# A change to a kernel

A Trainium2 kernel in raw Bass. Each change is traced through the code before it is run; then its result is given, and at the end why.

## The inputs

From the reference program:

~~~python
D_MODEL = 1024
BATCH = 1
SEQ = 512
DEPTH = 1
HEAD_DIM = 64
ATTN_PAIRS = ((128, 1), (512, 4), (2048, 16))
ATTN_GROUPS = 3
ATTN_HEADS_PER_GROUP = 8
ATTN_BLOCK = 64
ROPE_THETA = 10000.0
RET_HEADS = 8
RET_QK_DIM = 64
RET_V_DIM = 128
RET_CHUNK = 128
MOE_GROUPS = 8
MOE_EXPERTS_PER_GROUP = 8
MOE_N_EXPERTS = MOE_GROUPS * MOE_EXPERTS_PER_GROUP
MOE_TOP_K = 2
MOE_HIDDEN = 512
MOE_BLOCK = 128
NORM_EPS = 1e-6
ATTN_W = ATTN_GROUPS * ATTN_HEADS_PER_GROUP * HEAD_DIM
ATTN_OUT_W = ATTN_HEADS_PER_GROUP * HEAD_DIM
RET_QK_W = RET_HEADS * RET_QK_DIM
RET_V_W = RET_HEADS * RET_V_DIM
IN_SPLIT_POINTS = (ATTN_W, 2 * ATTN_W, 3 * ATTN_W,
                   3 * ATTN_W + RET_QK_W, 3 * ATTN_W + 2 * RET_QK_W,
                   3 * ATTN_W + 2 * RET_QK_W + RET_V_W,
                   3 * ATTN_W + 2 * RET_QK_W + 2 * RET_V_W)
IN_W = IN_SPLIT_POINTS[-1] + 2 * D_MODEL
DEPTH_2 = 2
MLSTM_HEADS = 4
MLSTM_QK_DIM = 64
MLSTM_V_DIM = 128
MLSTM_CHUNK = 128
def setup_inputs(seed=0):
    out = dict(first_inputs(seed))
    for name, value in second_inputs(seed + 1).items():
        if name != "x":
            out[name + "_2"] = value
    return out
def setup_inputs(seed=0):
    import zlib
    import numpy as np
    out = dict(_drawn_inputs(seed))
    spreads = {}
    factors = {'b_branch_gate': 2.9, 'moe_b_group': 4.155, 'attn_sinks_2': 4.065}
    for name, (base, spread) in spreads.items():
        noise = np.random.default_rng([zlib.crc32(name.encode()), seed]).standard_normal(out[name].shape)
        drawn = base * np.exp(spread * noise) if base else spread * noise
        out[name] = __import__('jax').numpy.asarray(drawn.astype(out[name].dtype))
    for name, factor in factors.items():
        out[name] = (out[name] * factor).astype(out[name].dtype)
    return out
~~~

## The kernel

This version passes the check below. Parts that the changes do not touch are left out, as marked.

~~~python
from contextlib import ExitStack
import numpy as np
import concourse.bass as bass
from concourse import mybir
F32 = mybir.dt.float32
F32R = mybir.dt.float32r
I32 = mybir.dt.int32
U32 = mybir.dt.uint32
ACT = mybir.ActivationFunctionType
ALU = mybir.AluOpType
AX = mybir.AxisListType
P = 128
D = 1024
S = 512
NT = S // P
KC = D // P
BANK = 512
# ... lines 18 to 21 left out
HEADS = 8
DH = 64
# ... lines 24 to 26 left out
DV = 128
STRIP = (2 * NT - 1) * P
EXPERTS = 64
EGROUPS = 8
PER_GROUP = EXPERTS // EGROUPS
HID = 512
FC = HID // P
ARENA = 17024
CAP = 32
SPILL = 2 * S // CAP - 1
BLOCKS = EXPERTS + SPILL
NO_ROW = 1 << 20
ROUTES = EGROUPS + EXPERTS
LAYERS = 2
MH = 4
CONV = 4
FCONV = 3
W_AK = 2056
W_GATES = 1536
W_AQ = 1544
FF = 2816
FB = FF // P
# ... lines 49 to 55 left out
TABLES = {}
def tables():
    p = np.arange(P)[:, None]
    parts = {"ident": np.eye(P)}
# ... lines 60 to 79 left out
    rel = np.arange(STRIP)[None] - (NT - 1) * P - p
    parts["rel"] = rel * np.ones((P, 1))
    at = 0
# ... lines 83 to 88 left out
class Arena:
    def __init__(self, whole, at=0):
        self.whole, self.at = whole, at
    def __call__(self, *shape):
        n = int(np.prod(shape))
        view = self.whole[:, self.at:self.at + n]
        self.at += n
        assert self.at <= self.whole.shape[1], self.at
        if len(shape) > 1:
            names = "abcd"[:len(shape)]
            view = view.rearrange(f"p ({' '.join(names)}) -> p {' '.join(names)}",
                                  **{x: m for x, m in zip(names, shape)})
        return view
def build(nc, t, const, out):
    ctx = ExitStack()
    with ctx:
        def sb(name, shape, dt=F32):
            return ctx.enter_context(nc.sbuf_tensor(name, shape, dt))
        stage_sems = {}
        def sem(name):
            return ctx.enter_context(nc.semaphore(name))
        stage_done = {me: sem("stage_done_" + me) for me in ("pe", "dve", "act")}
        stage_entered = {me: sem("stage_entered_" + me) for me in ("pe", "dve", "act", "pool")}
        stage_open = sem("stage_open")
        unit_loaded = [sem(f"unit_loaded{i}") for i in range(RING)]
        unit_used = sem("unit_used")
        expert_loaded = [sem(f"expert_loaded{i}") for i in range(6)]
        pair_used = sem("pair_used")
        down_used = sem("down_used")
# ... lines 118 to 124 stand in the diff
        chosen_loaded = [sem(f"chosen_loaded{i}") for i in range(NT)]
        sp_passed = sem("sp_passed")
        rows_sent = sem("rows_sent")
        half_high = sem("half_high")
        half_low = sem("half_low")
        spill_loaded = sem("spill_loaded")
        spill_used = sem("spill_used")
        spill_next = sem("spill_next")
        gates_loaded = sem("gates_loaded")
        out_stored = sem("out_stored")
        table_out = sem("table_out")
        gathered = [sem("gathered0"), sem("gathered1")]
# ... lines 137 to 157 left out
        Z = type("Sems", (), stage_sems)
        with ExitStack() as plain:
            wide = plain.enter_context(nc.sbuf_tensor("wide", [P, 6, UNIT], F32))
        with ExitStack() as plain:
            ring = plain.enter_context(nc.sbuf_tensor("ring", [P, RING, UNIT], F32))
            xn = plain.enter_context(nc.sbuf_tensor("xn", [P, NT, D], F32))
            xnT = plain.enter_context(nc.sbuf_tensor("xnT", [P, KC, S], F32))
            rows = plain.enter_context(nc.sbuf_tensor("rows", [P, 4, D], F32))
            h = plain.enter_context(nc.sbuf_tensor("h", [P, NT, D], F32))
            arena = plain.enter_context(nc.sbuf_tensor("arena", [P, ARENA], F32))
# ... lines 168 to 174 left out
        small = sb("small", [P, 512])
        ps = ctx.enter_context(nc.psum_tensor("ps", [P, 8, BANK], F32))
        def table(name):
            at, n = TABLES[name]
            return cst[:, at:at + n]
        ident = table("ident")
        class Chain:
            def __init__(self, eng, done):
                self.eng, self.done, self.n = eng, done, 0
            def __call__(self, ins):
                self.n += 1
                ins.then_inc(self.done, 1)
                self.eng.wait_ge(self.done, self.n)
        passed = {}
        layer_base = {}
        def next_stage(eng, me, chain=None):
# ... lines 191 to 220 left out
        def high_act(a, q, parts=range(4)):
            if parts[0]:
                pass
            elif current["l"] is None:
                a.wait_ge(unit_loaded[q % 2], 16 * (q // 2 + 1))
                if q >= 2:
                    a.wait_ge(unit_used, q - 1)
            else:
                wait_layer_unit(a, q)
                if q == Q_AKV:
                    a.wait_ge(gates_loaded, current["l"] * 16 + 16)
                a.wait_ge(unit_used, current["l"] * LAYER_UNITS + (U_LAYERS + q - 1))
            for part in parts:
                cols = unit_quarter(q, part)
                nc.scalar.activation(ring_r[:, 2 + q % 2, cols], ring[:, q % 2, cols], ACT.Copy).then_inc(half_high, 1)
        def low_pool(pool, q):
            for part in range(4):
                cols = unit_quarter(q, part)
                pool.wait_ge(half_high, quarter_count(q, part))
                nc.gpsimd.tensor_tensor(ring_r[:, q % 2, cols], ring[:, q % 2, cols], ring_r[:, 2 + q % 2, cols].bitcast(F32),
                                        ALU.subtract).then_inc(half_low, 1)
        def wait_halves(pe, q, part):
            pe.wait_ge(half_low, quarter_count(q, part))
        def halves(q):
            return ring_r[:, 2 + q % 2], ring_r[:, q % 2]
        def chunks_of_unit(q, cols=BANK):
            return [w.rearrange("p (c n) -> p c n", n=cols) for w in halves(q)]
        def passes(xs, ws, weights_left=False):
            pairs = [(xs[0], ws[0]), (xs[1], ws[0]), (xs[0], ws[1])]
            return [(w, x) if weights_left else (x, w) for x, w in pairs]
        def products(bank, xs, ws, weights_left=False, start=True, stop=True):
# ... lines 252 to 256 left out
        def norm_dve(v, link, src, row, dst, squares=None, loaded=None, row_loaded=None):
# ... lines 258 to 288 left out
        def tile_norms_dve(v, link, src, row, dst, row_loaded=None):
# ... lines 290 to 309 left out
        def turn_pe(pe, src, chunks, ready=None, bank0=0, emptied=None, before=0):
            n = 0
            for i in range(NT):
                if ready is not None:
                    pe.wait_ge(ready, i + 1)
                view = src[:, i, :].rearrange("k (p c) -> k c p", c=chunks)
                for c0 in range(0, chunks, 4):
                    if n >= 4:
                        pe.wait_ge(emptied or Z.turned_kept, before + n - 3)
                    for c in range(4):
                        ins = nc.tensor.transpose(ps[:, bank0 + n % 4, c * P:(c + 1) * P], view[:, c0 + c, :], ident)
                    ins.then_inc(Z.turned, 1)
                    n += 1
        def turn_act(a, dst, chunks, bank0=0, before=0):
            n = 0
            for i in range(NT):
                for c0 in range(0, chunks, 4):
                    a.wait_ge(Z.turned, before + n + 1)
                    nc.scalar.activation(dst[:, c0:c0 + 4, i * P:(i + 1) * P],
                                         ps[:, bank0 + n % 4, :].rearrange("p (c k) -> p c k", c=4),
                                         ACT.Copy).then_inc(Z.turned_kept, 1)
                    n += 1
        def turn_low_dve(v, dst, low, bank0=0, in_place=True):
            n = 0
            for i in range(NT):
                for c0 in range(0, dst.shape[1], 4):
                    v.wait_ge(Z.turned_kept, n + 1)
                    if in_place:
                        v.wait_ge(Z.turned, 2 * i + 2)
                    nc.vector.tensor_tensor(low(slice(c0, c0 + 4), i), ps[:, bank0 + n % 4, :].rearrange("p (c k) -> p c k", c=4),
                                            dst[:, c0:c0 + 4, i * P:(i + 1) * P].bitcast(F32), ALU.subtract).then_inc(Z.turned_low, 1)
                    n += 1
# ... lines 342 to 350 left out
        def rope(src, tmp, dst, cos, sin, heads, paired=False):
# ... lines 352 to 390 left out
        def value_heads(kt, n):
            return (X.vr_low, X.vr_high)[n // 4][:, kt, n % 4 * DV:(n % 4 + 1) * DV]
        SHIFTED = [slice(max(0, i * P - HALF), min(S, i * P + HALF)) for i in range(NT + 1)]
# ... lines 394 to 496 left out
        def half_of(n):
            return slice(DH * (n % 2), DH * (n % 2) + DH)
# ... lines 499 to 648 left out
        def mixer_act(a, M):
            if M.leaves is not None:
                left = X.o1 if M.leaves == 1 else X.o2
                a.dma_start(spilled[M.leaves - 1].rearrange("(p i) n -> p i n", i=NT), left).then_inc(Z.spilled_out, 16)
            for what, k in M.steps():
                if what == "chunk":
                    e, c = k
                    kind, u, i, _ = M.job(e)
# ... lines 657 to 666 left out
                elif what == "rot":
                    m = M.entries[k][1]
                    a.wait_ge(Z.turned, m + 1)
                    nc.scalar.activation(M.heads[m // NT][:, :, m % NT * P:(m % NT + 1) * P], ps[:, dense_bank(k), :].rearrange("p (c k) -> p c k", c=4), ACT.Copy,
                                         scale=M.scales[m // NT]).then_inc(Z.turned_kept, 1)
# ... lines 672 to 688 left out
                elif what == "values" and not M.merges and (2 * k + 2) % M.attention.per_tile == 0:
# ... lines 690 to 740 left out
        def log_sigmoid_dve(v, link, x, w, out, done=None):
# ... lines 742 to 759 left out
        class R:
            lay = Arena(arena, 8192)
            w = lay(2, NT, S)
            rel = lay(STRIP)
            strip = lay(2, STRIP)
            assert lay.at == 14976
# ... lines 766 to 882 stand in the diff
                    for n in parts for i in range(NT)]
        class M:
            lay = Arena(arena_r)
            yT = (lay(KC, S), lay(KC, S))
            mT = yT
            at = lay.at
            lay = Arena(arena, at)
            part = lay(NT, BANK)
# ... lines 891 to 979 stand in the diff
                x = dst[:, i, half * BANK:(half + 1) * BANK]
                v.wait_ge(Z.proj_ready, n + 1)
                nc.vector.tensor_tensor(x, x, ps[:, n % 4, :], ALU.add).then_inc(Z.taken_dve, 1)
        normed_rows = nc.dram_tensor("normed_rows", (S, D), F32).ap()
        slot_table = nc.dram_tensor("slot_table", (CAP * BLOCKS, 2), I32).ap()
        expert_rows = nc.dram_tensor("expert_rows", (2 * S, D), F32).ap()
        gates = small[:, 400:400 + 2 * NT].rearrange("p (i k) -> p i k", k=2)
        spill_info = small[:, 408:408 + SPILL + 1].bitcast(I32)
        class G:
            lay = Arena(arena)
            w = lay(KC, ROUTES)
            bias = lay(ROUTES)
# ... lines 992 to 1004 left out
            part = lay(NT, EXPERTS)
            place = lay(NT, EXPERTS)
            count = lay(EXPERTS)
            further = lay(EXPERTS)
            cum = lay(EXPERTS)
            first = lay(EXPERTS)
# ... lines 1011 to 1030 left out
                nc.tensor.matmul(ps[:, 4 + i % 2, (i // 2) * EXPERTS:(i // 2 + 1) * EXPERTS], table("before"), G.either[:, i, :], start=True, stop=(i == 0))
# ... lines 1032 to 1158 left out
        X_BANK, GATE_BANK, UP_BANK, GATE_T_BANK, UP_T_BANK, DOWN_BANK = range(6)
# ... lines 1160 to 1419 left out
        UP_PAIRS = 2
        DOWN_BLOCKS = 4
        HIGH_BLOCKS = 4
# ... lines 1423 to 1477 left out
            def of(name):
                return t[name][bass.ds(l, 1)]
# ... lines 1480 to 1757 left out
                elif what == "values" and (2 * k + 2) % window.per_tile == 0:
# ... lines 1759 to 2091 left out
        UP_BANKS = (4, 7, 5, 6, 0, 1, 2, 3)
        def up_product_pe(pe, n, part):
            j, s_ = divmod(n, 2)
# ... lines 2095 to 2120 left out
        def up_dve(v, link):
            for j in range(FB):
                for s_ in range(2):
                    n = 2 * j + s_
                    bank = ps[:, UP_BANKS[n % 8]]
# ... lines 2126 to 2135 left out
        def up_act(a):
            def newest(n):
                j, s_ = divmod(n, 2)
# ... lines 2139 to 2153 left out
        def down_pe(pe):
            last = (LAYER_UNITS - 1 - Q_DOWN) * DOWN_BLOCKS
            def product(b, i, half):
                _, ws = down_of(b)
# ... lines 2158 to 2184 left out
        def down_split_dve(v):
            for b in range(FB):
                v.wait_ge(Z.act_high, b + 1)
                nc.vector.tensor_tensor(Y.act_low[:, b], Y.act[:, b], Y.act_high[:, b % HIGH_BLOCKS].bitcast(F32),
                                        ALU.subtract).then_inc(Z.act_low, 1)
        STAGES_PER_LAYER = 4
        def layer_loop(eng, me, body):
# ... lines 2192 to 2194 left out
                current["l"] = l
                body(l)
            assert passed[me] == before + STAGES_PER_LAYER
            del layer_base[me]
            current["l"] = None
# ... lines 2200 to 2207 stand in the diff
                return w[:, :, j * BANK:(j + 1) * BANK]
# ... lines 2209 to 2216 stand in the diff
            return us
        block = ctx.enter_context(nc.Block())
        @block.sync
        def _(sp):
            for i in range(NT):
                sp.dma_start(h[:, i, :], t["x"][0, i * P:(i + 1) * P]).then_inc(x_loaded[i], 16)
            sp.dma_start(rows[:, 0], t["norm_mix_w"].partition_broadcast(P)).then_inc(first_row_loaded, 16)
            sp.dma_start(cst[:, :], const[:, 0:KEPT]).then_inc(consts_loaded, 16)
            for u, src in enumerate(first_units()):
                if u >= 2:
                    sp.wait_ge(unit_used, u - 1)
                sp.dma_start(ring[:, u % 2].rearrange("p (c n) -> p c n", n=src.shape[2]), src).then_inc(unit_loaded[u % 2], 16)
# ... lines 2229 to 2234 left out
        def _(pe):
            def nxt():
                next_stage(pe, "pe")
            pe.wait_ge(consts_loaded, 16)
            turn_pe(pe, xn, KC, Z.rows_ready, emptied=Z.turned_low)
            nxt()
            for g in ORDER:
                mixer_pe(pe, mixer_of(g))
                nxt()
            mixer_pe(pe, mixer_ret())
# ... lines 2245 to 2254 stand in the diff
            jobs_pe(pe, tiles_jobs(U_MIXED, M.mT, "dve") + tiles_jobs(U_MIXED + 1, M.mT, "dve"))
            nxt()
            turn_pe(pe, xn, KC, Z.rows_ready)
            nxt()
# ... lines 2259 to 2277 left out
        def _(v):
            link = Chain(v, Z.dve_chain)
            def nxt():
                next_stage(v, "dve", link)
            norm_dve(v, link, h, rows[:, 0], xn, loaded=x_loaded, row_loaded=first_row_loaded)
# ... lines 2283 to 2288 stand in the diff
            mixer_dve(v, link, mixer_ret())
# ... lines 2290 to 2300 stand in the diff
            add_results_dve(v, h)
            nxt()
            v.wait_ge(moe_rows_loaded, 32)
            tile_norms_dve(v, link, h, rows[:, 0], xn)
# ... lines 2305 to 2313 left out
            def layer(l):
# ... lines 2315 to 2323 left out
                finish_dve(v, link, kept_last, rows[:, 3])
# ... lines 2325 to 2327 left out
        def _(pool):
            def nxt():
                next_stage(pool, "pool")
            for units in ((0,), (1, 2, 3), (4, 5, 6), (7, 8, 9), (10, 11, 12, 13)):
# ... lines 2332 to 2340 stand in the diff
            route_pool(pool)
            nxt()
            experts_pool(pool)
            nxt()
# ... lines 2345 to 2347 left out
            def layer(l):
                for units in ((0,), (1, 2, 3, 4, 5), range(6, Q_DOWN + 1), range(Q_DOWN + 1, LAYER_UNITS)):
                    for q in units:
                        low_pool(pool, q)
                    nxt()
            layer_loop(pool, "pool", layer)
        @block.scalar
        def _(a):
            link = Chain(a, Z.act_chain)
            def nxt():
# ... lines 2358 to 2375 stand in the diff
            a.dma_start(h[:, :, :], t["x"][0].rearrange("(i p) d -> p i d", p=P)).then_inc(Z.more_loaded, 16)
            a.dma_start(rows[:, 0], t["norm_moe_w"].partition_broadcast(P)).then_inc(moe_rows_loaded, 16)
            a.dma_start(rows[:, 1], t["norm_final_w"].rearrange("(a n) -> a n", a=1).partition_broadcast(P)).then_inc(moe_rows_loaded, 16)
            turn_act(a, M.mT[0], KC)
            high_act(a, U_MIXED + 1)
# ... lines 2381 to 2383 left out
            tile_roots_act(a, h, xn)
            a.wait_ge(Z.rows_ready, NT)
            a.dma_start(normed_rows.rearrange("(i p) d -> p i d", p=P), xn[:, :, :]).then_inc(normed_stored, 16)
# ... lines 2387 to 2447 left out
~~~

## The check

Each version is built for the chip and then run in the instruction-level simulator with its race detector on. The run must end, and the outputs must be finite and agree with the reference within bounds. A version can fail by a data race, a semaphore race, a deadlock, NaN or inf, wrong values, a read of memory that it has not written, or a refusal by the build. The simulator fills memory that was never written with NaN and refuses most reads of bytes that still belong to an earlier tile. The race detector takes semaphore waits and drains, with what follows from them, as order. Queue order serves between TensorE's matmuls and transposes, except in the row-tile case below; on another engine it does not order a compute instruction's write after an earlier compute instruction's read, whatever the distance. It also counts as data races, when nothing orders them, two engines on one PSUM bank and 32-partition quadrant, reads included; two matmuls from different row tiles of one tiling mode into one bank and quadrant; and two Pool instructions in which different Q7 cores both read or both write the same 16 partitions, the cores being counted from each operand's start partition. A wait on an engine's compute instruction covers its earlier compute instructions. Most reads of SBUF or PSUM bytes last written under another tensor's name are refused, padding included.

## Change 1, to the kernel above

~~~diff
--- before.py
+++ after.py
@@ -118,7 +118,10 @@
         consts_loaded = sem("consts_loaded")
         x_loaded = [sem(f"x_loaded{i}") for i in range(NT)]
         first_row_loaded = sem("first_row_loaded")
-        mixer_rows_loaded = sem("mixer_rows_loaded")
+        decays_loaded = sem("decays_loaded")
+        gain_loaded = sem("gain_loaded")
+        att_bias_loaded = sem("att_bias_loaded")
+        ret_bias_loaded = sem("ret_bias_loaded")
         moe_rows_loaded = sem("moe_rows_loaded")
         normed_stored = sem("normed_stored")
         layer_loaded = sem("layer_loaded")
@@ -766,117 +769,193 @@
             decay = small[:, 240:256]
             neg = small[:, 256:264]
             mid = small[:, 384:512]
-        def retain_pool(pool):
             lo, hi = (NT - 1) * P, NT * P
-            pool.wait_ge(Z.more_loaded, 16)
-            pool.wait_ge(Z.biased, 1)
-            chain = Chain(pool, Z.pool_chain)
-            for n in range(HEADS):
-                if n:
-                    pool.wait_ge(Z.strip_ready, n)
-                if n >= 2:
-                    pool.wait_ge(Z.scores_taken, NT * (n - 1))
-                f = R.strip[:, n % 2]
-                gf, gb = R.decay[:, n:n + 1], R.neg[:, n:n + 1]
-                nc.gpsimd.tensor_scalar(f[:, 0:lo], R.rel[:, 0:lo], gb, None, ALU.mult)
-                nc.gpsimd.tensor_scalar(f[:, hi:], R.rel[:, hi:], gf, None, ALU.mult)
-                nc.gpsimd.tensor_scalar(f[:, lo:hi], R.rel[:, lo:hi], 0.0, gf, ALU.max, ALU.mult)
-                chain(nc.gpsimd.tensor_scalar(R.mid, R.rel[:, lo:hi], 0.0, gb, ALU.min, ALU.mult))
-                nc.gpsimd.tensor_tensor(f[:, lo:hi], f[:, lo:hi], R.mid, ALU.add).then_inc(Z.strip_asked, 1)
-                pool.wait_ge(Z.exp_ready, n + 2)
-                chain(nc.gpsimd.tensor_tensor(R.mid, ident, f[:, lo:hi], ALU.mult))
-                nc.gpsimd.tensor_tensor(f[:, lo:hi], f[:, lo:hi], R.mid, ALU.add).then_inc(Z.strip_ready, 1)
-        def retain_pe(pe):
-            def scores(n, key_tiles):
-                r = slice(DH * (n % 2), DH * (n % 2) + DH)
-                for kt in key_tiles:
-                    if kt >= 2:
-                        pe.wait_ge(Z.scores_taken, NT * n + kt - 1)
-                    elif n >= 2:
-                        pe.wait_ge(Z.scores_taken, NT * (n - 2) + kt + 3)
-                    nc.tensor.matmul(ps[:, 2 * (n % 2) + kt % 2, :], X.kT[r, n // 2, kt * P:(kt + 1) * P], X.qT[r, n // 2, :],
-                                     start=True, stop=True).then_inc(Z.scores_ready, 1)
-            scores(0, range(NT))
-            for n in range(HEADS):
-                if n + 1 < HEADS:
-                    scores(n + 1, (0, 1))
-                pe.wait_ge(Z.scores_taken, NT * n + NT)
-                if n >= 2:
-                    pe.wait_ge(Z.mixed_taken, n - 1)
-                for i in range(NT):
-                    for kt in range(NT):
-                        ins = nc.tensor.matmul(ps[:, 4 + n % 2, i * P:(i + 1) * P], R.w[:, n % 2, kt, i * P:(i + 1) * P],
-                                               value_heads(kt, n), start=(kt == 0), stop=(kt == NT - 1))
-                ins.then_inc(Z.mixed_ready, 1)
-                if n + 1 < HEADS:
-                    scores(n + 1, (2, 3))
-        def retain_dve(v, link):
-            v.wait_ge(Z.rows_loaded, 32)
+            gain = rows[:, 1]
+            att_bias, ret_bias = rows[:, 2], rows[:, 3]
+            gates = (rows[:, 2:4], rows[:, 0:4:3])
+        def gate_tile(half, i):
+            return R.gates[half][:, i // 2, i % 2 * BANK:(i % 2 + 1) * BANK]
+        def decays_dve(v, link):
+            v.wait_ge(decays_loaded, 32)
             w = [small[:, 264 + 16 * j:280 + 16 * j] for j in range(3)]
             log_sigmoid_dve(v, link, R.decay, w, R.decay)
-            nc.vector.tensor_scalar(R.neg, R.decay[:, HEADS:], -1.0, None, ALU.mult).then_inc(Z.biased, 1)
-            lo = (NT - 1) * P
-            def normed(n):
-                v.wait_ge(Z.mixed_ready, n + 1)
-                stats = small[:, 320:344].rearrange("p (i s) -> p i s", i=NT)
-                mv = small[:, 344:352].rearrange("p (i s) -> p i s", i=NT)
-                std = small[:, 352:356]
-                for i in range(NT):
-                    ins = nc.vector.bn_stats(stats[:, i, :], ps[:, 4 + n % 2, i * P:(i + 1) * P])
-                link(ins)
-                for i in range(NT):
-                    ins = nc.vector.bn_aggr(mv[:, i, :], stats[:, i, :])
-                ins.then_inc(Z.moments, 1)
-                v.wait_ge(Z.deviation, n + 1)
-                link(nc.vector.reciprocal(small[:, 356:360], std))
-                for i in range(NT):
-                    ins = nc.vector.tensor_scalar(xn[:, i, n * DV:(n + 1) * DV], ps[:, 4 + n % 2, i * P:(i + 1) * P],
-                                                  mv[:, i, 0:1], small[:, 356 + i:357 + i], ALU.subtract, ALU.mult)
-                ins.then_inc(Z.mixed_taken, 1)
-            for n in range(HEADS):
-                v.wait_ge(Z.strip_ready, n + 1)
+            link(nc.vector.tensor_scalar(R.neg, R.decay[:, HEADS:], -1.0, None, ALU.mult))
+        def decays_act(a):
+            a.wait_ge(Z.exp_asked, 1)
+            nc.scalar.activation(small[:, 264:280], small[:, 264:280], ACT.Exp).then_inc(Z.exp_ready, 1)
+        def retain_steps():
+            first, apart = 1, 14
+            at = 0
+            yield "strips", 0
+            for n in range(2 * NT):
+                for c in range(KC):
+                    yield "chunk", (n, c)
+                    p, off = divmod(at - first, apart)
+                    if 0 <= p < HEADS // 2:
+                        if off == 0:
+                            yield "scores", (p, 0)
+                            yield "scores", (p, 1)
+                        elif off == 4:
+                            yield "scores", (p, 2)
+                        elif off == 6:
+                            yield "scores", (p, 3)
+                        elif off == 10 and p + 1 < HEADS // 2:
+                            yield "strips", p + 1
+                        elif off == 11:
+                            yield "values", p
+                    if off == 5 and 1 <= p <= HEADS // 2:
+                        yield "normed", p - 1
+                    if p == 2 and off == 9:
+                        yield "half", 0
+                    at += 1
+                if n % NT == NT - 1:
+                    yield "silu", n // NT
+        def retain_pool(pool, chain, pairs):
+            for n in range(2 * pairs[0], 2 * pairs[-1] + 2):
+                if n == 0:
+                    pool.wait_ge(Z.more_loaded, 16)
                 if n >= 2:
-                    v.wait_ge(Z.mixed_ready, n - 1)
-                for kt in range(NT):
-                    v.wait_ge(Z.scores_ready, NT * n + kt + 1)
-                    nc.vector.tensor_tensor(R.w[:, n % 2, kt, :], ps[:, 2 * (n % 2) + kt % 2, :],
-                                            R.strip[:, n % 2, lo - kt * P:lo - kt * P + S], ALU.mult).then_inc(Z.scores_taken, 1)
-                if n:
-                    normed(n - 1)
-            normed(HEADS - 1)
+                    pool.wait_ge(Z.scores_taken, 2 * NT * (n // 2))
+                f = R.strip[:, n % 2, R.lo:R.hi]
+                rel = R.rel[:, R.lo:R.hi]
+                gf, gb = R.decay[:, n:n + 1], R.neg[:, n:n + 1]
+                nc.gpsimd.tensor_scalar(f, rel, 0.0, gf, ALU.max, ALU.mult)
+                chain(nc.gpsimd.tensor_scalar(R.mid, rel, 0.0, gb, ALU.min, ALU.mult))
+                nc.gpsimd.tensor_tensor(f, f, R.mid, ALU.add).then_inc(Z.strip_asked, 1)
+                pool.wait_ge(Z.exp_ready, n + 1)
+                chain(nc.gpsimd.tensor_tensor(R.mid, ident, f, ALU.mult))
+                nc.gpsimd.tensor_tensor(f, f, R.mid, ALU.add).then_inc(Z.strip_ready, 1)
+                pool.wait_ge(Z.strip_ready, n + 1)
+        def retain_pe(pe):
+            jobs = gate_jobs()
+            for what, k in retain_steps():
+                if what == "chunk":
+                    job_chunk_pe(pe, jobs, k[0], k[1], 2)
+                elif what == "scores":
+                    p, kt = k
+                    s_ = NT * p + kt
+                    if s_ >= 2:
+                        pe.wait_ge(Z.scores_taken, 2 * (s_ - 1))
+                    for x in range(2):
+                        nc.tensor.matmul(ps[:, 2 + 2 * (kt % 2) + x, :], X.kT[half_of(x), p, kt * P:(kt + 1) * P], X.qT[half_of(x), p, :],
+                                         start=True, stop=True).then_inc(Z.scores_ready, 1)
+                elif what == "values":
+                    pe.wait_ge(Z.scores_taken, 2 * NT * (k + 1))
+                    for x in range(2):
+                        if k:
+                            pe.wait_ge(Z.mixed_taken, 2 * (k - 1) + x + 1)
+                        for i in range(NT):
+                            for kt in range(NT):
+                                ins = nc.tensor.matmul(ps[:, 6 + x, i * P:(i + 1) * P], R.w[:, x, kt, i * P:(i + 1) * P],
+                                                       value_heads(kt, 2 * k + x), start=(kt == 0), stop=(kt == NT - 1))
+                        ins.then_inc(Z.mixed_ready, 1)
+        def pair_stats(x):
+            stats = small[:, 264:312].rearrange("p (x i s) -> p x i s", x=2, i=NT)[:, x]
+            mv = small[:, 312:328].rearrange("p (x i s) -> p x i s", x=2, i=NT)[:, x]
+            return stats, mv
+        pair_var = small[:, 313:328:2]
+        pair_std = small[:, 328:336]
+        pair_rstd = small[:, 336:344]
+        def retain_dve(v, link):
+            for what, k in retain_steps():
+                if what == "scores":
+                    p, kt = k
+                    for x in range(2):
+                        if kt == 0:
+                            v.wait_ge(Z.strip_ready, 2 * p + x + 1)
+                            if p:
+                                v.wait_ge(Z.mixed_ready, 2 * (p - 1) + x + 1)
+                        v.wait_ge(Z.scores_ready, 2 * (NT * p + kt) + x + 1)
+                        nc.vector.tensor_tensor(R.w[:, x, kt, :], ps[:, 2 + 2 * (kt % 2) + x, :],
+                                                R.strip[:, x, R.lo - kt * P:R.lo - kt * P + S], ALU.mult).then_inc(Z.scores_taken, 1)
+                elif what == "values":
+                    for x in range(2):
+                        stats, mv = pair_stats(x)
+                        v.wait_ge(Z.mixed_ready, 2 * k + x + 1)
+                        for i in range(NT):
+                            ins = nc.vector.bn_stats(stats[:, i, :], ps[:, 6 + x, i * P:(i + 1) * P])
+                        link(ins)
+                        for i in range(NT):
+                            ins = nc.vector.bn_aggr(mv[:, i, :], stats[:, i, :])
+                    ins.then_inc(Z.moments, 1)
+                elif what == "normed":
+                    v.wait_ge(Z.deviation, k + 1)
+                    link(nc.vector.reciprocal(pair_rstd, pair_std))
+                    for x in range(2):
+                        _, mv = pair_stats(x)
+                        n = 2 * k + x
+                        for i in range(NT):
+                            ins = nc.vector.tensor_scalar(xn[:, i, n * DV:(n + 1) * DV], ps[:, 6 + x, i * P:(i + 1) * P],
+                                                          mv[:, i, 0:1], pair_rstd[:, NT * x + i:NT * x + i + 1], ALU.subtract, ALU.mult)
+                        ins.then_inc(Z.mixed_taken, 1)
+                    v.wait_ge(Z.mixed_taken, 2 * k + 2)
+                elif what == "half":
+                    v.wait_ge(gain_loaded, 16)
+                    v.wait_ge(Z.silu_ready, 1)
+                    for i in range(NT):
+                        gated_tile_dve(v, link, k, i).then_inc(Z.gated, 1)
+        def gated_tile_dve(v, link, half, i):
+            x = xn[:, i, half * BANK:(half + 1) * BANK]
+            link(nc.vector.tensor_tensor(x, x, R.gain[:, half * BANK:(half + 1) * BANK], ALU.mult))
+            return nc.vector.tensor_tensor(x, x, gate_tile(half, i), ALU.mult)
         def retain_act(a):
-            a.dma_start(rows[:, 1], t["ret_gn_w"].partition_broadcast(P)).then_inc(mixer_rows_loaded, 16)
-            a.dma_start(rows[:, 2:4].rearrange("p a n -> p (a n)"), t["b_branch_gate"].partition_broadcast(P)).then_inc(mixer_rows_loaded, 16)
-            a.dma_start(R.decay[:, 0:HEADS], t["ret_decay_fwd"].partition_broadcast(P)).then_inc(Z.rows_loaded, 16)
-            a.dma_start(R.decay[:, HEADS:], t["ret_decay_bwd"].partition_broadcast(P)).then_inc(Z.rows_loaded, 16)
             at, n_rel = TABLES["rel"]
             a.dma_start(R.rel, const[:, at:at + n_rel]).then_inc(Z.more_loaded, 16)
-            a.wait_ge(Z.exp_asked, 1)
-            nc.scalar.activation(small[:, 264:280], small[:, 264:280], ACT.Exp).then_inc(Z.exp_ready, 1)
-            def strip(n):
-                a.wait_ge(Z.strip_asked, n + 1)
-                nc.scalar.activation(R.strip[:, n % 2], R.strip[:, n % 2], ACT.Exp).then_inc(Z.exp_ready, 1)
-            strip(0)
-            strip(1)
-            for n in range(HEADS):
-                if n + 2 < HEADS:
-                    strip(n + 2)
-                a.wait_ge(Z.moments, n + 1)
-                nc.scalar.activation(small[:, 352:356], small[:, 345:352:2], ACT.Sqrt, bias=table("eps")).then_inc(Z.deviation, 1)
-        def jobs_pe(pe, jobs):
-            for n, (u, pairs, _) in enumerate(jobs):
-                first = n == 0 or jobs[n - 1][0] != u
-                if n >= 4:
-                    who = jobs[n - 4][2]
-                    count = sum(j[2] == who for j in jobs[:n - 3])
-                    pe.wait_ge(Z.taken_dve if who == "dve" else Z.taken_act, count)
-                for c, (left, right) in enumerate(pairs):
-                    if first and 4 * c % len(pairs) == 0:
-                        wait_halves(pe, u, 4 * c // len(pairs))
-                    ins = nc.tensor.matmul(ps[:, n % 4, 0:right.shape[1]], left, right, start=(c == 0), stop=(c == len(pairs) - 1))
+            a.dma_start(R.gain, t["ret_gn_w"].partition_broadcast(P)).then_inc(gain_loaded, 16)
+            a.wait_ge(Z.more_loaded, 16)
+            for what, k in retain_steps():
+                if what == "chunk":
+                    n, c = k
+                    half, i = divmod(n, NT)
+                    if i == 2 and c % 2:
+                        high_act(a, U_GATE + half + 1, (c // 2,))
+                    if c == KC - 1:
+                        a.wait_ge(Z.proj_ready, n + 1)
+                        if half and i >= 2:
+                            a.wait_ge(Z.gated, NT)
+                        nc.scalar.activation(gate_tile(half, i), ps[:, n % 2, :], ACT.Copy).then_inc(Z.taken_act, 1)
+                elif what == "strips":
+                    if k:
+                        a.wait_ge(Z.scores_taken, 2 * NT * k)
+                    for x in range(2):
+                        n = 2 * k + x
+                        f = R.strip[:, x]
+                        nc.scalar.activation(f[:, 0:R.lo], R.rel[:, 0:R.lo], ACT.Exp, scale=R.neg[:, n:n + 1])
+                        nc.scalar.activation(f[:, R.hi:], R.rel[:, R.hi:], ACT.Exp, scale=R.decay[:, n:n + 1])
+                        a.wait_ge(Z.strip_asked, n + 1)
+                        nc.scalar.activation(f[:, R.lo:R.hi], f[:, R.lo:R.hi], ACT.Exp).then_inc(Z.exp_ready, 1)
+                elif what == "values":
+                    a.wait_ge(Z.moments, k + 1)
+                    nc.scalar.activation(pair_std, pair_var, ACT.Sqrt, bias=table("eps")).then_inc(Z.deviation, 1)
+                elif what == "silu":
+                    a.wait_ge(Z.taken_act, NT * (k + 1))
+                    ins = nc.scalar.activation(R.gates[k], R.gates[k], ACT.Silu)
+                    if k == 0:
+                        ins.then_inc(Z.silu_ready, 1)
+                elif what == "half":
+                    a.wait_ge(Z.gated, NT)
+                    a.dma_start(R.att_bias, t["b_branch_gate"][:, 0:D].partition_broadcast(P)).then_inc(att_bias_loaded, 16)
+        def job_chunk_pe(pe, jobs, n, c, banks):
+            job = jobs[n]
+            u, pairs, takers = job[0], job[1], [j[2] for j in jobs]
+            each = len(pairs) // (len(pairs) // 3)
+            if c == 0 and n >= banks:
+                who = takers[n - banks]
+                pe.wait_ge(Z.taken_dve if who == "dve" else Z.taken_act, takers[:n - banks + 1].count(who))
+            first = n == 0 or jobs[n - 1][0] != u
+            for x in range(each * c, each * c + each):
+                left, right = pairs[x]
+                if first and 4 * x % len(pairs) == 0:
+                    wait_halves(pe, u, 4 * x // len(pairs))
+                ins = nc.tensor.matmul(ps[:, n % banks, 0:right.shape[1]], left, right, start=(x == 0), stop=(x == len(pairs) - 1))
+            if each * c + each == len(pairs):
                 ins.then_inc(Z.proj_ready, 1)
                 if n + 1 == len(jobs) or jobs[n + 1][0] != u:
                     release_unit(pe)
+        def jobs_pe(pe, jobs):
+            for n, job in enumerate(jobs):
+                for c in range(len(job[1]) // 3):
+                    job_chunk_pe(pe, jobs, n, c, 4)
         def tiles_jobs(u, src, taker, chunks=KC, parts=(0,), cols=BANK):
             ws = chunks_of_unit(u, cols)
             return [(u, [x for c in range(chunks) for x in passes([y[:, c, i * P:(i + 1) * P] for y in src], [w[:, c, n * BANK:(n + 1) * BANK] for w in ws])], taker)
@@ -891,89 +970,120 @@
             at = lay.at
             assert at + 4 * S <= 13184
             aT = (Arena(arena_r, at)(4, S), Arena(arena_r, 14976)(4, S))
-            gate = Arena(arena, 13184)(2, BANK)
+            gate = Arena(arena, 12288)(2, BANK)
             xT = (xnT_high, h_low)
         def low_of(low):
             return lambda chunks, i: low[:, chunks, i * P:(i + 1) * P]
-        def gate_dve(v):
-            v.wait_ge(Z.probs_ready, 1)
-            nc.vector.tensor_tensor(M.aT[1], X.yT, M.aT[0].bitcast(F32), ALU.subtract)
-            for n in range(2 * NT):
-                half, i = divmod(n, NT)
-                x = xn[:, i, half * BANK:(half + 1) * BANK]
-                nc.vector.tensor_tensor(x, x, rows[:, 1, half * BANK:(half + 1) * BANK], ALU.mult).then_inc(Z.weighted, 1)
-                v.wait_ge(Z.weighted, n + 1)
-                v.wait_ge(Z.taken_act, n + 1)
-                ins = nc.vector.tensor_tensor(x, x, M.gate[:, n % 2], ALU.mult)
-                ins.then_inc(Z.gated if half == 0 else Z.rows_ready, 1)
-        def gate_act(a):
-            nc.scalar.activation(M.aT[0], X.yT, ACT.Copy).then_inc(Z.probs_ready, 1)
-            high_act(a, U_GATE + 1)
-            for n in range(2 * NT):
-                a.wait_ge(Z.proj_ready, n + 1)
-                if n >= 2:
-                    m = n - 1
-                    a.wait_ge(Z.gated, min(m, NT))
-                    if m > NT:
-                        a.wait_ge(Z.rows_ready, m - NT)
-                nc.scalar.activation(M.gate[:, n % 2], ps[:, n % 4, :], ACT.Silu).then_inc(Z.taken_act, 1)
-                if n == 5:
-                    high_act(a, U_GATE + 2)
         U_GATE, U_MERGE, U_MIXED, FIRST_UNITS = 13, 15, 22, 24
+        def gate_jobs():
+            return tiles_jobs(U_GATE, M.xT, "act") + tiles_jobs(U_GATE + 1, M.xT, "act")
         def merge_jobs():
             u = U_MERGE
-            jobs = tiles_jobs(u, M.aT, "act", chunks=4, parts=(0, 1), cols=D)
-            for n in range(2):
-                jobs += tiles_jobs(u + 1 + n, M.xT, "dve")
-            for n in range(2):
-                jobs += tiles_jobs(u + 3 + 2 * n, M.yT, "act")
-                jobs += tiles_jobs(u + 4 + 2 * n, M.xT, "dve")
+            def of(jobs, what, half):
+                return [job + (what, half, i) for i, job in enumerate(jobs)]
+            jobs = of(tiles_jobs(u, M.xT, "dve"), "att_gate", 0)
+            for half in range(2):
+                jobs += of(tiles_jobs(u + 1, M.aT, ("dve", "act")[half], chunks=4, parts=(half,), cols=D), "att", half)
+            jobs += of(tiles_jobs(u + 2, M.xT, "dve"), "att_gate", 1)
+            for half in range(2):
+                jobs += of(tiles_jobs(u + 3 + 2 * half, M.yT, "act"), "ret", half)
+                jobs += of(tiles_jobs(u + 4 + 2 * half, M.xT, "dve"), "ret_gate", half)
             return jobs
-        def merge_dve(v):
-            gates = [n for n, j in enumerate(merge_jobs()) if j[2] == "dve"]
-            for k, n in enumerate(gates):
-                ret = n >= 16
-                half, i = (k // NT) % 2, k % NT
-                col = (BANK * half) + (D if ret else 0)
-                brow = rows[:, 2:4].rearrange("p a n -> p (a n)")[:, col:col + BANK]
-                x = xn[:, i, half * BANK:(half + 1) * BANK]
-                v.wait_ge(Z.proj_ready, n + 1)
-                nc.vector.tensor_tensor(M.gate[:, k % 2], ps[:, n % 4, :], brow, ALU.add).then_inc(Z.taken_dve, 1)
-                v.wait_ge(Z.gated, k + 1)
-                if not ret:
-                    if k == 0:
-                        v.wait_ge(Z.taken_act, 2 * NT)
-                    nc.vector.tensor_tensor(x, x, M.gate[:, k % 2], ALU.mult).then_inc(Z.weighted, 1)
-                else:
-                    if i == 0:
-                        v.wait_ge(Z.taken_act, 2 * NT + NT * (half + 1))
-                    nc.vector.tensor_tensor(M.gate[:, k % 2], M.gate[:, k % 2], M.part[:, i], ALU.mult).then_inc(Z.rows_ready, 1)
-                    v.wait_ge(Z.rows_ready, k - 2 * NT + 1)
-                    nc.vector.tensor_tensor(x, x, M.gate[:, k % 2], ALU.add).then_inc(Z.weighted, 1)
-                v.wait_ge(Z.weighted, k + 1)
+        def merge_pe(pe):
+            jobs = merge_jobs()
+            for n, job in enumerate(jobs):
+                for c in range(len(job[1]) // 3):
+                    job_chunk_pe(pe, jobs, n, c, 4)
+                if n < NT:
+                    pe.wait_ge(Z.rows_ready, n + 1)
+                    view = xn[:, n, :].rearrange("k (p c) -> k c p", c=KC)
+                    for half in range(2):
+                        m = 2 * n + half
+                        if m >= 4:
+                            pe.wait_ge(Z.turned_low, m - 3)
+                        for c in range(4):
+                            ins = nc.tensor.transpose(ps[:, 4 + m % 4, c * P:(c + 1) * P], view[:, 4 * half + c, :], ident)
+                        ins.then_inc(Z.turned, 1)
+                if n == 2:
+                    pe.wait_ge(Z.act_low, 4)
+        def merge_dve(v, link):
+            gates = 0
+            v.wait_ge(gain_loaded, 16)
+            for i in range(NT):
+                gated_tile_dve(v, link, 1, i).then_inc(Z.rows_ready, 1)
+            v.wait_ge(att_bias_loaded, 16)
+            for n, (_, _, _, what, half, i) in enumerate(merge_jobs()):
+                cols = slice(half * BANK, (half + 1) * BANK)
+                x = xn[:, i, cols]
+                bank = ps[:, n % 4, :]
+                if what == "att_gate" and half == 0:
+                    v.wait_ge(Z.proj_ready, n + 1)
+                    nc.vector.tensor_tensor(M.part[:, i], bank, R.att_bias[:, cols], ALU.add).then_inc(Z.taken_dve, 1)
+                    gates += 1
+                    for m in (2 * i, 2 * i + 1):
+                        v.wait_ge(Z.turned_kept, m + 1)
+                        c0 = 4 * (m % 2)
+                        nc.vector.tensor_tensor(M.yT[1][:, c0:c0 + 4, i * P:(i + 1) * P], ps[:, 4 + m % 4, :].rearrange("p (c k) -> p c k", c=4),
+                                                M.yT[0][:, c0:c0 + 4, i * P:(i + 1) * P].bitcast(F32), ALU.subtract).then_inc(Z.turned_low, 1)
+                    if i == 1:
+                        v.wait_ge(Z.act_high, 4)
+                        for c in range(4):
+                            nc.vector.tensor_tensor(M.aT[1][:, c], X.yT[:, c], M.aT[0][:, c].bitcast(F32), ALU.subtract).then_inc(Z.act_low, 1)
+                elif what == "att" and half == 0:
+                    v.wait_ge(Z.proj_ready, n + 1)
+                    v.wait_ge(Z.gated, i + 1)
+                    v.wait_ge(Z.turned, 2 * i + 2)
+                    nc.vector.tensor_tensor(x, bank, M.part[:, i], ALU.mult).then_inc(Z.taken_dve, 1)
+                elif what in ("att_gate", "ret_gate"):
+                    g = M.gate[:, gates % 2]
+                    v.wait_ge(Z.proj_ready, n + 1)
+                    if what == "ret_gate":
+                        v.wait_ge(ret_bias_loaded, 16)
+                    bias = R.att_bias if what == "att_gate" else R.ret_bias
+                    nc.vector.tensor_tensor(g, bank, bias[:, cols], ALU.add).then_inc(Z.taken_dve, 1)
+                    gates += 1
+                    v.wait_ge(Z.gated, gates)
+                    if what == "att_gate":
+                        v.wait_ge(Z.taken_act, NT)
+                        link(nc.vector.tensor_tensor(x, x, g, ALU.mult))
+                    else:
+                        v.wait_ge(Z.taken_act, NT * (2 + half))
+                        link(nc.vector.tensor_tensor(g, g, M.part[:, i], ALU.mult))
+                        nc.vector.tensor_tensor(x, x, g, ALU.add).then_inc(Z.weighted, 1)
+                        v.wait_ge(Z.weighted, NT * half + i + 1)
         def merge_act(a):
-            k = 0
-            copies = 0
-            high_act(a, U_MERGE + 1)
-            for n, job in enumerate(merge_jobs()):
-                if n > 2 * NT and n % NT == 2:
-                    high_act(a, job[0] + 1)
-                if job[2] == "act":
+            gates = 0
+            for c in range(4):
+                nc.scalar.activation(M.aT[0][:, c], X.yT[:, c], ACT.Copy).then_inc(Z.act_high, 1)
+            for n, (u, _, _, what, half, i) in enumerate(merge_jobs()):
+                if what == "att" and (half, i) == (1, 0) or what != "att" and i == 2:
+                    high_act(a, u + 1)
+                if what == "att_gate" and half == 0:
+                    for m in (2 * i, 2 * i + 1):
+                        c0 = 4 * (m % 2)
+                        a.wait_ge(Z.turned, m + 1)
+                        nc.scalar.activation(M.yT[0][:, c0:c0 + 4, i * P:(i + 1) * P], ps[:, 4 + m % 4, :].rearrange("p (c k) -> p c k", c=4),
+                                             ACT.Copy).then_inc(Z.turned_kept, 1)
+                    a.wait_ge(Z.taken_dve, n + 1)
+                    nc.scalar.activation(M.part[:, i], M.part[:, i], ACT.Sigmoid).then_inc(Z.gated, 1)
+                    gates += 1
+                    if i == NT - 1:
+                        a.dma_start(R.ret_bias, t["b_branch_gate"][:, D:].partition_broadcast(P)).then_inc(ret_bias_loaded, 16)
+                elif what == "att" and half == 1:
                     a.wait_ge(Z.proj_ready, n + 1)
-                    if n < 2 * NT:
-                        half, i = divmod(n, NT)
-                        dst = xn[:, i, half * BANK:(half + 1) * BANK]
+                    a.wait_ge(Z.turned, 2 * i + 2)
+                    nc.scalar.activation(xn[:, i, BANK:], ps[:, n % 4, :], ACT.Copy).then_inc(Z.taken_act, 1)
+                elif what == "ret":
+                    a.wait_ge(Z.proj_ready, n + 1)
+                    if half == 0:
+                        a.wait_ge(Z.taken_dve, 2 * NT)
                     else:
-                        i = copies % NT
-                        dst = M.part[:, i]
-                        if copies >= 3 * NT:
-                            a.wait_ge(Z.rows_ready, i + 1)
-                    nc.scalar.activation(dst, ps[:, n % 4, :], ACT.Copy).then_inc(Z.taken_act, 1)
-                    copies += 1
-                else:
-                    a.wait_ge(Z.taken_dve, k + 1)
-                    nc.scalar.activation(M.gate[:, k % 2], M.gate[:, k % 2], ACT.Sigmoid).then_inc(Z.gated, 1)
-                    k += 1
+                        a.wait_ge(Z.weighted, i + 1)
+                    nc.scalar.activation(M.part[:, i], ps[:, n % 4, :], ACT.Copy).then_inc(Z.taken_act, 1)
+                elif what in ("att_gate", "ret_gate"):
+                    a.wait_ge(Z.taken_dve, [j[2] for j in merge_jobs()][:n + 1].count("dve"))
+                    nc.scalar.activation(M.gate[:, gates % 2], M.gate[:, gates % 2], ACT.Sigmoid).then_inc(Z.gated, 1)
+                    gates += 1
         def add_results_dve(v, dst):
             for n in range(2 * NT):
                 half, i = divmod(n, NT)
@@ -2200,8 +2310,8 @@
             passed[me] += (LAYERS - 1) * STAGES_PER_LAYER
         U_ATT, U_REST = 0, 9
         ORDER = (1, 2, 0)
-        STAGES_BEFORE_EXPERTS = 11
-        STAGES_BEFORE_SPILL = 12
+        STAGES_BEFORE_EXPERTS = 10
+        STAGES_BEFORE_SPILL = 11
         def first_units():
             w = t["w_in"][0].rearrange("(p c) n -> p c n", c=KC)
             def w_in(j):
@@ -2209,8 +2319,8 @@
             wr = t["w_ret_branch"][0].rearrange("(p c) n -> p c n", c=KC)
             wo = t["w_out"][0].rearrange("(p c) n -> p c n", c=KC)
             us = [w_in(j * GROUPS + g) for g in ORDER for j in range(3)]
-            us += [w_in(j) for j in (9, 11, 10, 12, 13, 14)]
-            us += [t["w_attn_branch"][0].rearrange("(p c) n -> p c n", c=4), w_in(15), w_in(16)]
+            us += [w_in(j) for j in (9, 11, 10, 12, 13, 14, 15)]
+            us += [t["w_attn_branch"][0].rearrange("(p c) n -> p c n", c=4), w_in(16)]
             for n in range(2):
                 us += [wr[:, :, n * BANK:(n + 1) * BANK], w_in(17 + n)]
             us += [wo[:, :, n * BANK:(n + 1) * BANK] for n in range(2)]
@@ -2245,10 +2355,7 @@
             nxt()
             retain_pe(pe)
             nxt()
-            jobs_pe(pe, tiles_jobs(U_GATE, M.xT, "act") + tiles_jobs(U_GATE + 1, M.xT, "act"))
-            turn_pe(pe, xn, KC, Z.rows_ready, bank0=4, emptied=Z.turned_low)
-            nxt()
-            jobs_pe(pe, merge_jobs())
+            merge_pe(pe)
             nxt()
             turn_pe(pe, xn, KC, emptied=Z.turned_low)
             pe.wait_ge(Z.turned_low, 2 * NT)
@@ -2283,6 +2390,7 @@
             v.wait_ge(Z.rows_ready, NT)
             turn_low_dve(v, xnT_high, h_low_of, in_place=False)
             nxt()
+            decays_dve(v, link)
             for g in ORDER:
                 mixer_dve(v, link, mixer_of(g))
                 nxt()
@@ -2290,11 +2398,7 @@
             nxt()
             retain_dve(v, link)
             nxt()
-            v.wait_ge(mixer_rows_loaded, 32)
-            gate_dve(v)
-            turn_low_dve(v, M.yT[0], low_of(M.yT[1]), bank0=4, in_place=False)
-            nxt()
-            merge_dve(v)
+            merge_dve(v, link)
             nxt()
             turn_low_dve(v, M.mT[0], low_of(M.mT[1]), in_place=False)
             v.wait_ge(Z.more_loaded, 16)
@@ -2332,9 +2436,13 @@
                 for u in units:
                     low_pool(pool, u)
                 nxt()
-            retain_pool(pool)
-            nxt()
-            for units in ((14, 15), range(16, 23), (23,), ()):
+            chain = Chain(pool, Z.pool_chain)
+            retain_pool(pool, chain, (0, 1))
+            low_pool(pool, U_GATE + 1)
+            retain_pool(pool, chain, (2, 3))
+            low_pool(pool, U_GATE + 2)
+            nxt()
+            for units in (range(16, 23), (23,), ()):
                 for u in units:
                     low_pool(pool, u)
                 nxt()
@@ -2358,18 +2466,18 @@
                 next_stage(a, "act", link)
             a.wait_ge(consts_loaded, 16)
             norm_act(a)
+            a.dma_start(R.decay[:, 0:HEADS], t["ret_decay_fwd"].partition_broadcast(P)).then_inc(decays_loaded, 16)
+            a.dma_start(R.decay[:, HEADS:], t["ret_decay_bwd"].partition_broadcast(P)).then_inc(decays_loaded, 16)
             turn_act(a, xnT_high, KC)
             high_act(a, 0)
             nxt()
+            decays_act(a)
             for g in ORDER:
                 mixer_act(a, mixer_of(g))
                 nxt()
             mixer_act(a, mixer_ret())
             nxt()
             retain_act(a)
-            nxt()
-            gate_act(a)
-            turn_act(a, M.yT[0], KC, bank0=4)
             nxt()
             merge_act(a)
             nxt()
~~~

### Trace

1. Hunks in order.
 - Semaphores: `mixer_rows_loaded` is split into four.
 - Retention: gate jobs are interleaved with head pairs. Job banks are 0-1, scores 2-5, values 6-7. `small` 240:344, `rows` 0-3, `R.strip` and `R.w` are touched.
 - `job_chunk_pe` replaces the body of `jobs_pe`.
 - `M.gate` moves to 12288. The merge is rewritten with `M.part`, `M.yT`, `M.aT` and transpose banks 4-7.
 - Stage constants fall by one, and units 15 and 16 swap.
 - PE, DVE, Pool and ACT lose the gate stage. Decay work moves to the first stages.

2. Stage and unit counts. PE now has initial, three mixers, ret, retain, merge: one fewer than before. DVE and ACT drop the same `nxt()`. Pool drops the `(14, 15)` tuple and keeps retain plus `(range(16, 23), (23,), ())`. The constants go 11 to 10 and 12 to 11. Units 9-15 are `w_in` of 9, 11, 10, 12, 13, 14, 15; 16 is the attention branch; 17 is `w_in(16)`; 18-21 alternate `wr` and `w_in`. `merge_jobs` uses 15, 16 (twice), 17, 18/19, 20/21. These agree.

3. Retain timetable (`first` 1, `apart` 14). Pair p has scores after chunks 1+14p, 5+14p and 7+14p, next strips at 11+14p, and values at 12+14p. Normed p-1 is at 6+14p. The last normed is at 1+56+5 = 62, inside 0..63, so all four pairs finish. "half" 0 is at 38, after normed 1 at 34 and silu 0 after chunk 31.

4. Do scores and values share a bank unsafely? `s_` waits for `scores_taken` 2*(s_-1), which covers both heads of s_-2, the last user of banks 2+2*(kt%2)+x. Heads 0 and 1 of a pair are different row tiles but use different banks. Values k wait for `scores_taken` 8(k+1), and for `mixed_taken` 2(k-1)+x+1 on bank 6+x. DVE rewrites `R.w[:, x]` only after `mixed_ready` 2(p-1)+x+1. Gate job n waits for `taken_act` n-1 on bank n%2. All are covered.

5. Strips. ACT writes the outer parts of `R.strip[:, x]` after `scores_taken` 8k; Pool writes the middle after the same count. Pool waits for `exp_ready` n+1, which covers ACT's earlier outer writes, and DVE waits for `strip_ready` 2p+x+1. `R.mid` is rewritten only after `pool.wait_ge(Z.strip_ready, n + 1)` or the ACT round trip. `lo-kt*P` runs from 384 to 0 with width 512, ending at 896 at most. The signs hold: columns below 384 have negative `rel` and use `neg`; columns from 512 have `rel` at least 1 and use `decay`.

6. Can Pool's order stop the stage? Pool does pairs 0 and 1, then low 14, then pairs 2 and 3, then low 15. ACT's high quarters of 14 come at chunks 17, 19, 21, 23, and PE needs them at chunk 32. Strips 2 on ACT come at 25, when Pool can already have finished low 14. High 15 comes at chunks 49-55, after strips 3 at 39. Quarter 0 of 15 waits for `unit_used` 14, met when job 3 releases unit 13. No cycle appears.

7. Statistics in `small`. Stats take 48 columns (264:312), mv 16 (312:328), std and rstd 8 each to 344. `pair_var` 313:328:2 gives eight columns. Are stats overwritten under a read? Pair k+1's `bn_stats` follow normed k, which waited for `deviation` k+1, after `moments`, after all `bn_aggr`. Mv and rstd are released by `v.wait_ge(Z.mixed_taken, 2 * k + 2)`. The old queue-order hazard is closed by real waits.

8. Rows. Half 0 gates occupy rows 2 and 3, half 1 rows 0 and 3. ACT writes row 3 again only after `Z.gated` NT, and the `att_bias` DMA into row 2 waits for the same. The `ret_bias` DMA into row 3 is issued after `taken_dve` 4. DVE did every half 1 gated tile before those, and a wait on an engine's compute instruction covers its earlier compute instructions. Silu 1 has no increment of its own; the stage end separates it from merge, though that code is left out.

9. Decays. `decays_loaded` reaches 32 by two DMAs, and DVE waits for 32. `R.decay` and `R.neg` (240:264) must now survive four mixer stages, and `exp_asked`/`exp_ready` share the first mixer stage. The mixers' use of `small` and of those semaphores is left out, so no fault is shown. The declaration of `Z.silu_ready` is also left out.

10. Merge memory. `M.yT` ends at 8192, part at 10240, `aT[0]` at 12288; gate now takes 12288:13312, over the finished `rel` and strip; `aT[1]` is 14976:17024. None overlap. `X.yT` is left out; the retention stage wrote 8192:14976 while keeping it.

11. Transposes. PE's m of 4 and up waits for `turned_low` m-3, DVE's low waits for `turned_kept` m+1, and ACT's copy waits for `turned` m+1, so each bank 4-7 has one user at a time. `rows_ready` n+1 precedes the reads of `xn`. DVE overwrites half 0 and ACT half 1 only after `turned` 2i+2. PE waits for `act_low` 4 before job 4, and DVE makes these after `act_high` 4, so both `aT` halves exist. This wait sits after n = 2; DVE's i = 1 needs only job 1 and m = 2, 3, so it cannot block.

12. Does PE read `M.yT[1]` at job 16 without waiting for `turned_low` 8? No direct wait exists. But job 8 waits for `taken_dve` 5, the first half 0 "att" product, which DVE issues after all eight lows. DVE itself waited for all eight `turned_kept`. Both halves are ordered.

13. Merge gates. At job 12 ACT waits for the dve count 4+4+1 = 9; DVE has made exactly that. Both use `M.gate[:, 0]` (gates = 4), and DVE then waits for `gated` 5. Index 0 returns at gates = 6, after the linked multiply. Ret half 0 copies into `part` after `taken_dve` 8; half 1 after `weighted` i+1. DVE waits for `taken_act` 4, 8 and 12, matching att, ret 0 and ret 1. Last trip, job 31: its bank waits for taker 27, `taken_act` 12, met. `weighted` ends at 8.

14. Merge units. High 16 at job 2 needs `unit_used` 15, met in retain. High 17 at job 8 needs 16, met after job 3. High 18 at job 14 needs 17, met after job 11. Later ones follow one job group behind, to 22. `each` is 12//4 = 3 or 24//8 = 3, and unit 16's first job waits for all four quarters at x = 0, 3, 6, 9.

15. Operands. Each DVE instruction has at most one PSUM input; the Trainium skill's PSUM page states that limit. Pool touches only SBUF. ACT's pointer scale is a `[P, 1]` operand, which the ScalarE page lists.

16. No printed access is left unordered and every count meets its increments. The riskiest new access is PE's read of `M.yT[1]`, closed by the bank wait on `Z.taken_dve` 5. What remains is unseen use of `small` 240:264 and unseen semaphore names. The forecast is a pass.

Verdict before the run: it passes the check (chance of passing: 80 in 100).

### Result

The version passed the check.

## Why change 1 passed

A near version deadlocked:

~~~text
DeadlockException: Deadlock detected!
simulate(): machine quiescent with 52 timeline(s) still parked — deadlock:
  core 0 I-10626: parked on SemWait { wait: SyncWait { sync_type: semaphore, id: 157, ant_name: Some("pool_chain"), wait_mode: sem_ge_imm, wait_value: Some(17), wait_reg: None }, receive_overhead_ns: 35 }
  core 0 I-11926: parked on SemWait { wait: SyncWait { sync_type: semaphore, id: 184, ant_name: Some("strip_asked"), wait_mode: sem_ge_imm, wait_value: Some(5), wait_reg: None }, receive_overhead_ns: 8 }
[cut]
~~~

From that version to this one:

~~~diff
--- before.py
+++ after.py
@@ -811,7 +811,5 @@
                 if n % NT == NT - 1:
                     yield "silu", n // NT
-        def retain_pool(pool, pairs):
-            chain = Chain(pool, Z.pool_chain)
-            chain.n = 2 * HEADS // 2 * pairs[0]
+        def retain_pool(pool, chain, pairs):
             for n in range(2 * pairs[0], 2 * pairs[-1] + 2):
                 if n == 0:
@@ -2439,7 +2437,8 @@
                     low_pool(pool, u)
                 nxt()
-            retain_pool(pool, (0, 1))
+            chain = Chain(pool, Z.pool_chain)
+            retain_pool(pool, chain, (0, 1))
             low_pool(pool, U_GATE + 1)
-            retain_pool(pool, (2, 3))
+            retain_pool(pool, chain, (2, 3))
             low_pool(pool, U_GATE + 2)
             nxt()
~~~

The easiest place to break was Pool's running count. `Chain.__call__` adds 1 to `self.n`, increments `self.done` by 1 and waits for `self.n`, so the Python count must equal the increments really made. `retain_pool` calls `chain` twice per head. Pairs 0 and 1 are four heads, so `pool_chain` stands at 8 when the second call starts. The single `chain = Chain(pool, Z.pool_chain)`, passed to both calls, carries that 8 across `low_pool(pool, U_GATE + 1)`, which has its own semaphore. The next wait is for 9, and the last of the eight heads waits for 16.

The near version built a new `Chain` per call and preset `chain.n = 2 * HEADS // 2 * pairs[0]`. For `(2, 3)` this is 16 // 2 * 2 = 16, not 8. The first chained instruction of head 4 raised the semaphore to 9 and waited for 17, which matches I-10626. Pool therefore never issued the add that increments `strip_asked` for head 4, and the wait of I-11926 for 5 is ACT's `a.wait_ge(Z.strip_asked, n + 1)` with n = 4. The deciding rule comes from the code and is confirmed by the message: a wait above all increments that can still arrive never ends.

The trace in hindsight. The forecast was right. One sentence is false: step 7 ends with an "old queue-order hazard", but the kernel before the change passed the check. In it, `link(ins)` after `bn_stats` already waited for the earlier reads of `mv`, and the wait on `Z.deviation` covered the reads of `stats`. The other steps hold.

The trace missed the near version's risk. Step 6 asks whether Pool's order can stop the stage, but checks only quarters and strips. Step 16 says "every count meets its increments", yet `pool_chain` was not counted. The statement holds: 8 increments before the second call, 16 at the end. The other counts stand on recount, among them `taken_dve` 5 before job 8 and normed 3 after chunk 62.

Steps 8, 9 and 10 rested partly on left-out lines: the stage end, the mixers' use of `small` and `exp_ready`, and the place of `X.yT`. The pass settles those doubts for the simulator; no chip run is shown.

To carry over. When a helper that keeps a running semaphore count is split into several calls, recount the increments made before each later call and compare them with the count its first wait starts from.
